# A change to a kernel

A Trainium2 kernel in raw Bass. Each change is traced through the code before it is run; then its result is given, and at the end why.

## The inputs

From the reference program:

~~~python
D_MODEL = 1024
BATCH = 1
SEQ = 512
DEPTH = 2
N_MIXERS = 2
HEAD_DIM_A = 64
DIL_GROUPS = ((128, 1), (512, 4), (2048, 16))
HEADS_PER_GROUP_A = 6
N_HEADS_A = HEADS_PER_GROUP_A * len(DIL_GROUPS)
WIDTH_A = N_HEADS_A * HEAD_DIM_A
N_BUCKETS = 32
T5_MAX_DISTANCE = 1024
N_HEADS_B = 16
QK_NOPE_DIM = 64
QK_ROPE_DIM = 32
V_HEAD_DIM = 64
Q_LORA_RANK = 256
KV_LORA_RANK = 128
WIDTH_B = N_HEADS_B * V_HEAD_DIM
IN_B = Q_LORA_RANK + KV_LORA_RANK + QK_ROPE_DIM + WIDTH_B
ROPE_THETA = 10000.0
Q_BLOCK = 128
DEPTH_A = (DEPTH + N_MIXERS - 1) // N_MIXERS
DEPTH_B = DEPTH // N_MIXERS
DEEPNORM_ALPHA = (2.0 * DEPTH) ** 0.25
DEEPNORM_BETA = (8.0 * DEPTH) ** -0.25
LN_EPS = 1e-5
RMS_EPS = 1e-6
NEG_INF = -1e30
N_META = 16
D_RNN = D_MODEL
LRU_HEADS = 16
LRU_HEAD_DIM = D_RNN // LRU_HEADS
CONV_A = 4
LRU_C = 8.0
D_CONV = D_MODEL
CONV_B = 3
N_GROUPS = 4
EXPERTS_PER_GROUP = 8
N_EXPERTS = N_GROUPS * EXPERTS_PER_GROUP
TOP_K = 2
D_EXPERT = D_MODEL // 2
BLK = 128
def setup_inputs(seed=0):
    out = dict(first_inputs(seed))
    for name, value in second_inputs(seed + 1).items():
        if name != "x":
            out[name + "_2"] = value
    return out
def setup_inputs(seed=0):
    import zlib
    import numpy as np
    out = dict(_drawn_inputs(seed))
    spreads = {}
    factors = {'c': 2.848,
     'rel_bias': 8.0,
     'ada_b': 8.0,
     'a_w_in': 4.845,
     'a_w_out': 6.33,
     'b_w_in': 2.958,
     'b_q_norm': 8.0,
     'b_w_uq': 8.0,
     'b_kv_norm': 8.0,
     'b_w_out': 2.967,
     'lru_conv_b_2': 3.353,
     'lru_b_a_2': 41.419,
     'lru_b_i_2': 21.352,
     'moe_b_group_2': 5.532,
     'moe_b_expert_2': 17.858}
    for name, (base, spread) in spreads.items():
        noise = np.random.default_rng([zlib.crc32(name.encode()), seed]).standard_normal(out[name].shape)
        drawn = base * np.exp(spread * noise) if base else spread * noise
        out[name] = __import__('jax').numpy.asarray(drawn.astype(out[name].dtype))
    for name, factor in factors.items():
        out[name] = (out[name] * factor).astype(out[name].dtype)
    return out
~~~

## The kernel

This version passes the check below. Parts that the changes do not touch are left out, as marked.

~~~python
from collections import deque
from contextlib import ExitStack
import numpy as np
import concourse.bass as bass
from concourse import mybir
F32 = mybir.dt.float32
BF16 = mybir.dt.bfloat16
I32 = mybir.dt.int32
U32 = mybir.dt.uint32
ALU = mybir.AluOpType
ACT = mybir.ActivationFunctionType
AX = mybir.AxisListType
P = 128
D = 1024
DC = D // P
S = 512
NT = S // P
META = 16
TM = META + S
GROUPS = 3
HPG = 6
HD = 64
WA = GROUPS * HPG * HD
GW = HPG * HD
GC = GW // P
NB = 32
# ... lines 27 to 33 left out
SCALE_B = float(QW) ** -0.5
# ... lines 35 to 55 left out
def bucket(rel):
    half, exact = NB // 2, NB // 4
# ... lines 58 to 61 left out
def constants():
    d = 255 - np.arange(2 * 256)
    sel = np.zeros((NB + 1, GROUPS, 512), np.float32)
    for g, dil in enumerate(DILS):
# ... lines 66 to 70 left out
        for i in range(512):
            sel[bucket(rel[i]) if ok[i] else NB, g, i] = 1.0
    heads = np.zeros((HPG, GC, P), np.float32)
# ... lines 74 to 81 left out
FIRST_MODS = (0, 2, 1, 3)
# ... lines 83 to 89 left out
def plan_slabs():
    out = [("ada", 0, s) for s in FIRST_MODS]
# ... lines 92 to 150 left out
    after = [[order[i - 1]] if i else [] for i in range(len(order))]
    if hold:
        after[1:4] = [], [order[0]], [order[1], order[2]]
    return after
def with_router(out, l, order, hold=False):
    j = []
    for t, done_ in zip(order, routers_after(order, hold)):
        j += [f"{out}_{t}"] + [f"router{l}_{s}" for s in done_]
# ... lines 159 to 166 stand in the diff
    j += [f"fac_{c}" for c in range(9)]
    j += [f"outA_{t}" for t in range(NT)]
    j += [f"lat_{c}" for c in range(3)] + ["kr4", "rms0", "rms1", "lat_3"] + ["gateb1", "sgB_0", "sgB_1"] + [f"vB_{t}" for t in range(NT)]
    j += ["qr_0", "kn_0", "qn_0", "kn_2", "qn_2"]
    j += [f"sgB_{c}" for c in range(2, DC)]
    for h in range(4, HB, 2):
        j += [f"qr_{h}"] * (h % 4 == 0) + [f"kn_{h}", f"qn_{h}"]
    j += [f"outB_{t}" for t in range(NT)]
# ... lines 175 to 186 left out
for _i, (_l, _s) in enumerate(LATE_MODS):
    FILL_A.setdefault(MOD_AT[_i], []).append(f"mod{_l}_{_s}")
# ... lines 189 to 197 left out
UNITS_A = [(0, 2 * c + i, n) for c in range(GC) for n in range(NT) for i in range(2)] + \
    [(g, h, None) for g in (1, 2) for h in range(HPG)]
# ... lines 200 to 205 left out
def build(nc, a, out):
    with ExitStack() as ctx:
        def sb(name, shape, dt=F32):
            return ctx.enter_context(nc.sbuf_tensor(name, shape, dt))
        def sem(name):
            return ctx.enter_context(nc.semaphore(name))
# ... lines 212 to 217 left out
        before = sb("before", [P, P], BF16)
# ... lines 219 to 222 left out
        mod = sb("mod", [P, 2, 24])
# ... lines 224 to 228 left out
        negm = sb("negm", [P, GROUPS, NT, HPG])
        den = arena[:, 25472:25472 + GROUPS * NT * HPG].rearrange("p (g t h) -> p g t h", g=GROUPS, t=NT)
# ... lines 231 to 239 left out
        order_i = mod[0:NE].rearrange("p l n -> p (l n)")[:, 0:1].bitcast(I32)
        over_i = sb("over_i", [1, NOVER + 1], I32)
        gates = arena[:, 25584:25594].rearrange("p (k t) -> p k t", k=2)
        ps = ctx.enter_context(nc.psum_tensor("ps", [P, 8, 512], F32))
# ... lines 244 to 246 left out
        HT = at(6144, DC * TM).rearrange("p (c t) -> p c t", t=TM)
# ... lines 248 to 251 left out
        bias0 = at(R0 + 9216, HPG * 384).rearrange("p (h j) -> p h j", j=384)
        bias12 = [at(R0 + 11520 + 768 * g, HPG * P).rearrange("p (h j) -> p h j", j=P) for g in range(2)]
        scores_sb = [at(R0 + 13056 + 512 * i, 512) for i in range(3)]
        pt_a = [at(4608, 512), at(R0 + 14592, 512), lnp[:, 1, 0:512], lnp[:, 1, 512:D]]
        x_first = at(qkv_at[1], NT * D).rearrange("p (t d) -> p t d", d=D)
# ... lines 257 to 277 left out
        oT_b = HT[:, :, META:TM]
# ... lines 279 to 336 left out
        brow = at(R0 + 256, 1536).rearrange("p (g i) -> p g i", g=3)
        bsel = at(R0 + 1792, 1536).rearrange("p (g i) -> p g i", g=3)
        relb = at(R0 + 3328, 18)
        hsel = lnp[0:HPG, 0, 0:GC * P].rearrange("p (c f) -> p c f", f=P)
# ... lines 341 to 345 left out
        bvec = dram("bias_vectors", [HPG, 3, 512])
        x1_d = dram("x1_rows", [S, D])
        h_d = [dram(f"h_rows{l}", [(TM, S)[l], D]) for l in range(2)]
        ya_d = [dram(f"assignment_rows{l}", [2 * (TM, S)[l], D]) for l in range(2)]
        ya_half = [y.rearrange("r (h d) -> (r h) d", h=2) for y in ya_d]
        slab_landed = [sem(f"slab_landed{i}") for i in range(SLABS)]
        proj_done = sem("proj_done")
        proj_free = [sem(f"proj_free{i}") for i in range(2)]
        prow_set, prow_in = sem("prow_set"), sem("prow_in")
        consts_in, numbers_set, hot_ready = sem("consts_in"), sem("numbers_set"), sem("hot_ready")
        rot_in = sem("rot_in")
        meta_back = sem("meta_back")
        fold_meta_set = sem("fold_meta_set")
        x_in, meta_in, x_back, x1_out, x1_back = (sem(n) for n in ("x_in", "meta_in", "x_back", "x1_out", "x1_back"))
        pool_own, pool_set = sem("pool_own"), sem("pool_set")
        vec_own, act_own = sem("vec_own"), sem("act_own")
        csilu_ready, mod_row, mod_sum = sem("csilu_ready"), sem("mod_row"), sem("mod_sum")
        diag_ready = sem("diag_ready")
        turned = sem("turned")
        turn_copied = [sem(f"turn_copied{h}") for h in range(2)]
        bvec_out, toep_in = sem("bvec_out"), sem("toep_in")
        scores_ready, scores_read = sem("scores_ready"), sem("scores_read")
        max_ready, probs_ready = sem("max_ready"), sem("probs_ready")
        pt_ready, pt_copied, pv_done, o_copied = (sem(n) for n in ("pt_ready", "pt_copied", "pv_done", "o_copied"))
        factors_ready, yT_ready, silu_ready = sem("factors_ready"), sem("yT_ready"), sem("silu_ready")
# ... lines 371 to 401 left out
        def tokens(tile):
            return slice(0, META) if tile == 4 else slice(META + P * tile, META + P * (tile + 1))
# ... lines 404 to 414 left out
        def taken(eng, name):
            eng.wait_ge(proj_free[JOB[name] % 2], JOB[name] // 2 + 1)
        def ht_wait(eng, k):
            for h in range(2):
                eng.wait_ge(turn_copied[h], TURNED[(k, 3)] + 1)
        def turn_scales(k, t, c):
            if k < 2:
                m = mod[:, 0, :] if k == 0 else fold1[:].rearrange("p i c -> p (i c)")
# ... lines 423 to 433 left out
        def turn_bank(n, h):
            return ps[:, 4 + 2 * (n % 2) + h, :]
        def done(eng, name):
            eng.wait_ge(proj_done, JOB[name] + 1)
# ... lines 438 to 457 left out
        def consumed(turn):
# ... lines 459 to 462 left out
            last = {
                "ada": lambda: f"mod{l}_{s}",
                "win_a": lambda: f"qkv{s[1]}_{(2, 5, 9)[s[0]]}" if s[0] < 3 else f"sgA_{3 * s[1] + 2}",
# ... lines 466 to 517 left out
        def _(sp):
            def dense(turn):
                if PREV[turn] is not None:
                    sp.wait_ge(*consumed(PREV[turn]))
                src = source(*STREAM[turn])
                sp.dma_start(shaped(turn, src.shape[1], src.shape[2]), src).then_inc(slab_landed[SLOT[turn]], 16)
            def experts(l):
                chosen, first = {}, TURN[("expert", l, (0, 0))]
                for _, _, (at_, w) in expert_stream(l):
                    turn = TURN[("expert", l, (at_, w))]
                    if (at_, w) == (FIXED, 0):
                        sp.wait_ge(order_ready, l + 1)
                    if at_ < FIXED:
                        chosen[at_] = at_
                    elif w == 0:
                        chosen[at_] = sp.value_load(order_i[RANK[at_]:RANK[at_] + 1, 0:1], min_val=0, max_val=NE - 1)
                    if PREV[turn] is not None:
                        sp.wait_ge(*consumed(PREV[turn]))
                    if turn == first + RING:
                        sp.wait_ge(*((yT_ready, DC) if l == 0 else (comb_done, COMBINED[(3, 3)] + 1)))
                    if turn == first + RING + 1:
                        done(sp, f"router{l}_3")
                    if turn == first + RING + 2:
                        sp.wait_ge(h_out, 16 * (5 if l == 0 else 9))
                        sp.wait_ge(xe_landed[NPR * l % 2], 16 * (NPR * l // 2 + 1))
                    sp.dma_start(expert_slab(turn, w), expert_source(l, chosen[at_], w)).then_inc(slab_landed[SLOT[turn]], 16)
# ... lines 544 to 547 left out
                sp.wait_ge(y_ready, NBS * (l + 1))
                sp.wait_ge(route_ready, l + 1)
                n_over = sp.value_load(over_i[0:1, NOVER:NOVER + 1], min_val=0, max_val=NOVER)
                with sp.If(n_over > 0):
                    for j in range(NOVER):
                        with sp.If(n_over > j):
                            if j:
                                sp.wait_ge(o["y"], j)
                            e = sp.value_load(over_i[0:1, j:j + 1], min_val=0, max_val=NE - 1)
                            for w in range(3):
                                sp.dma_start(expert_slab(base + w, w), expert_source(l, e, w)).then_inc(o["w"], 16)
                            sp.wait_ge(o["out"], 16 * (j + 1))
                        with sp.Else():
                            sp.nop()
                with sp.Else():
                    sp.nop()
                for par in range(2):
                    sp.wait_ge(yo_sent[par], SENT(l, par))
                for t in ((4, 0, 1, 2, 3), range(NT))[l]:
                    r = rows_of(t)
                    sp.dma_start(yin[t][0:r], ya_d[l][2 * P * t:2 * P * t + 2 * r, :].rearrange("(p k) d -> p k d", k=2))\
# ... lines 569 to 578 stand in the diff
                sp.wait_ge(yin_in[t], 16)
            for turn in range(e0 + 3 * NE + 2, e1):
                dense(turn)
            experts(1)
        @block.tensor
        def _(pe):
            count = [0]
            def begin(name, ahead=0):
                n = count[0] + ahead
                assert JOBS[n] == name, (JOBS[n], name)
                if n >= 2:
                    pe.wait_ge(proj_free[n % 2], n // 2)
                return ps[:, 2 * (n % 2), :], ps[:, 2 * (n % 2) + 1, :]
            def end(ins):
                ins.then_inc(proj_done, 1)
                count[0] += 1
            def product(dst, pairs):
                for i, (w, m) in enumerate(pairs):
                    ins = pe.matmul(dst, w, m, start=i == 0, stop=i == len(pairs) - 1)
                return ins
            def turn_tile(k, t):
                n = TURNED[(k, t)]
                r = rows_of(t)
                src = x_first if k == 0 else X
                for h in range(2):
                    if n >= 2:
                        pe.wait_ge(turn_copied[0], n - 1)
                        pe.wait_ge(turn_copied[1], n - 1)
                    if (k - 1, t) in LN:
                        pe.wait_ge(normed, 2 * LN[(k - 1, t)] + 1 + h)
                    b = turn_bank(n, h)
                    for c in range(4):
                        f = P * (4 * h + c)
                        ins = pe.transpose(b[:, r * c:r * c + r], src[0:r, t, f:f + P], ident[0:r, 0:r])
                    ins.then_inc(turned, 1)
            def out_and_turn(k, order, out_tile, router=None, early=(), hold=False):
                after = routers_after(order, hold)
                for i, t in enumerate(order):
                    out_tile(t, (lambda: turn_tile(k, order[i - (2 if hold and i == 2 else 1)])) if i > hold else None)
# ... lines 618 to 620 left out
                    if hold and i == 2:
                        turn_tile(k, order[1])
                if early:
                    start_early(early, k)
                turn_tile(k, order[-1])
                if router:
                    router(order[-1])
            def router(l):
                def tile(t):
                    n = TURNED[((3, 5)[l], t)]
                    for h in range(2):
                        pe.wait_ge(turn_copied[h], n + 1)
                    pe.wait_ge(rw_in, 16 * 8)
                    b0, _ = begin(f"router{l}_{t}")
                    end(product(b0[0:rows_of(t), 0:36], [(HT[:, k, tokens(t)], rw[:, l, k, :]) for k in range(DC)]))
# ... lines 636 to 638 left out
            def chunk(banks, w, cols_, moving, m, lo, hi):
                for b, (s0, s1) in [(banks[0], moving)] if isinstance(moving[0], int) else zip(banks, moving):
                    c0, c1 = max(s0, lo), min(s1, hi)
                    if c0 < c1:
                        ins = product(b[0:m, c0 - s0:c1 - s0], [(w[:, k, cols_], HT[:, k, c0:c1]) for k in range(DC)])
                return ins
            def start_early(jobs, k, t=2, lo=0, hi=SPLIT):
                for h in range(2):
                    pe.wait_ge(turn_copied[h], TURNED[(k, t)] + 1)
                for i, (name, turn, w, cols_, moving) in enumerate(jobs):
                    if lo == 0:
                        landed(pe, turn)
                        started[name] = begin(name, i)
                    chunk(started[name], w, cols_, moving, P, lo, hi)
            def feature_major(name, w, cols_, moving, m=P):
                lo = SPLIT if name in started else 0
                banks = started.pop(name) if name in started else begin(name)
                end(chunk(banks, w, cols_, moving, m, lo, TM))
# ... lines 657 to 664 left out
            def start_out(name, ahead, tile, y, parts, made=None):
                started[name] = begin(name, ahead)
# ... lines 667 to 671 left out
            def token_major(name, tile, y, parts, middle=None):
                n = len(parts)
                ks = range(n - 1 if name in started else 0, n)
                b0, b1 = started.pop(name) if name in started else begin(name)
# ... lines 676 to 680 left out
                end(out_products(b1, 1, tile, y, parts, ks))
            def modulation(l, s):
                acc = slab(TURN[("ada", l, s)])[:, 0:512]
                pe.wait_ge(mod_sum, 6 * l + s + 1)
                b0, _ = begin(f"mod{l}_{s}")
                for m in range(4):
                    ins = pe.matmul(b0[:, m:m + 1], acc[:, P * m:P * (m + 1)], ones[:, 0:1], start=True, stop=True)
                end(ins)
            def gate_rows(l):
                pe.wait_ge(diag_ready, l + 1)
                b0, b1 = begin(f"gateb{l}")
                product(b0, [(ones[:], gate_b[:, 0:512])])
                end(product(b1, [(ones[:], gate_b[:, 512:1024])]))
            pe.wait_ge(pool_set, 3)
            pe.wait_ge(prow_in, 16 * 14)
            b0, _ = begin("params")
# ... lines 697 to 707 stand in the diff
                if i == 0:
                    pe.wait_ge(csilu_ready, 1)
                landed(pe, turn)
                b0, b1 = begin(name, ahead)
                for k in range(DC):
                    h = k % 2
                    ins = pe.matmul(b0[64 * h:64 * h + 64, :], csilu[:, 1, k:k + 1].to_broadcast([P, 64]), w[:, k, :],
                                    start=k < 2, stop=k >= DC - 2)
                ins.then_inc(mod_row, 1)
                return b1
            def mod_columns(i, b1):
                pe.wait_ge(mod_sum, i + 1)
                for m in range(4):
                    ins = pe.matmul(b1[:, 2 * m:2 * m + 2], mod_rows[i][:, P * m:P * (m + 1)], ident[:, 0:P:64], start=True, stop=True)
                end(ins)
            into = mod_product(0, 0)
            for i in range(1, 4):
# ... lines 725 to 737 stand in the diff
                t = 0 if i < 3 else 1 if i < 6 else 2
                turn = TURN[("win_a", 0, (t, g))]
                landed(pe, turn)
                w = shaped(turn, DC, GW)
                if t < 2:
                    c = i - 3 * t
                    feature_major(f"qkv{g}_{i}", w, slice(P * c, P * (c + 1)), WHOLE)
                else:
                    n = i - 6
                    b0, _ = begin(f"qkv{g}_{i}")
                    lhs = [(HT[:, k, META + P * n:META + P * (n + 1)] if g == 0 else
                            HT[:, k, META + n:TM:4]) for k in range(DC)]
                    end(product(b0[:, 0:GW], [(lhs[k], w[:, k, :]) for k in range(DC)]))
# ... lines 751 to 754 left out
            def rows_job(name):
                g = int(name[-1])
                pe.wait_ge(probs_ready, (24, 30, 36)[g])
                b0, _ = begin(name)
                for n in range(NT):
                    ins = pe.transpose(b0[0:HPG, P * n:P * (n + 1)], (negm if name[0] == "n" else den)[:, g, n, :], ident[:])
                end(ins)
            def scores_a(u):
                g, h, n = UNITS_A[u]
                if h == 0 and (n or 0) == 0:
                    taken(pe, f"qkv{g}_8")
                    taken(pe, f"qkv{g}_9")
# ... lines 767 to 781 left out
            def turn_probs(u, sp, width):
# ... lines 783 to 786 left out
                for i in range(width // P):
                    ins = pe.transpose(b[:, P * i:P * (i + 1)], sp[u % 3][:, P * i:P * (i + 1)], ident[:])
                ins.then_inc(pt_ready, 1)
            def pv_a(u):
# ... lines 791 to 795 left out
                o = ps[:, (7, 3)[pair % 2], :]
                if g == 0:
                    k0, k1 = max(0, n - 1), min(NT, n + 2)
                    terms = [(P * n, k, P * (k - k0), k == k0, k == k1 - 1) for k in range(k0, k1)]
                else:
                    terms = [(P * k, k, P * k, True, True) for k in range(NT)]
                for q, k, p, first, last in terms:
                    for i in range(2):
                        ins = pe.matmul(o[64 * i:64 * i + 64, q:q + P], v_g[g][:, k, HD * (h + i):HD * (h + i + 1)],
# ... lines 805 to 811 stand in the diff
                    scores_a(u)
                for name in FILL_A.get(u, []):
                    if name[:3] == "qkv":
                        qkv(int(name[3]), int(name[5:]))
                    elif name[:3] == "mod":
                        modulation(int(name[3]), int(name[5:]))
                    elif name == "gateb0":
                        gate_rows(0)
                    elif name[:-1] in ("negmax", "den"):
# ... lines 821 to 832 left out
            for c in range(9):
                b0, _ = begin(f"fac_{c}")
                end(product(b0, [(hsel[:, c % 3, :], rows_m[0:HPG, c // 3, :])]))
# ... lines 836 to 850 left out
            b0, _ = begin("kr4")
            for k in range(DC):
                i = ROPE * (k % 4)
                ins = pe.matmul(b0[i:i + ROPE, :], w[:, k, 3 * P:3 * P + ROPE], HT[:, k, META:TM], start=k < 4, stop=k >= 4)
            end(ins)
            pe.wait_ge(lat_sq, 3)
            b0, _ = begin("rms0")
            end(product(b0, [(ones[:], sgB[:, 0, :]), (ones[:], sgB[:, 1, :])]))
            b0, _ = begin("rms1")
            end(product(b0, [(ones[:], sgB[:, 2, :])]))
            pe.wait_ge(fold4_set, 1)
            taken(pe, "kr4")
            b0, _ = begin("lat_3")
            end(product(b0[0:ROPE, :], [(fold4, kr_parts)]))
# ... lines 865 to 878 left out
            for t in range(NT):
                b0, b1 = begin(f"vB_{t}")
                for h, b in enumerate((b0, b1)):
                    ins = pe.matmul(b, latB[:, 2, P * t:P * (t + 1)], wv[:, 8 * h:8 * h + 8, 1, :], start=True, stop=True)
                end(ins)
            def q_parts(name, h, heads, lo, hi):
                b0, _ = begin(name)
# ... lines 886 to 890 left out
                end(ins)
            def keys(h):
                if h % 4 == 0:
                    q_parts(f"qr_{h}", h, 4, NOPE, QW)
                b0, _ = begin(f"kn_{h}")
                for i in range(2):
                    ins = pe.matmul(b0[64 * i:64 * i + 64, :], wv[:, h + i, 0, :], latB[:, 2, :], start=True, stop=True)
                end(ins)
# ... lines 899 to 905 left out
            def scores_b(u):
                h, t = unit_b(u)
                U = NUA + u
# ... lines 909 to 920 left out
            def pv_b(u, ks):
                h, t = unit_b(u)
                U = NUA + u
# ... lines 924 to 955 left out
            pe.wait_ge(meta_in, 16)
            turn_tile(2, 4)
# ... lines 958 to 962 left out
            def lru_gates(c):
                pe.wait_ge(bd_in[c % 2], 16 * 4 * (c // 2 + 1))
                pe.wait_ge(xc_ready, c + 1)
                for i, name in enumerate(("ra", "ri")):
                    b0, b1 = begin(f"{name}_{c}")
                    for h, b in enumerate((b0, b1)):
                        ins = pe.matmul(b[:, 0:264], wa_bd[:, c % 2, i, :], xcs[c % 2][:, 264 * h:264 * h + 264], start=True, stop=True)
                    end(ins)
# ... lines 971 to 982 left out
            meta_banks = begin("metaC")
# ... lines 984 to 989 left out
            def meta_out():
                taken(pe, "metaC")
                pe.wait_ge(fold_meta_set, 1)
                b0, b1 = begin("outC_4")
                pe.matmul(b0[0:META, :], fold_meta, meta_parts[:, 0:512], start=True, stop=True).then_inc(half_out, 1)
                end(pe.matmul(b1[0:META, :], fold_meta, meta_parts[:, 512:D], start=True, stop=True))
# ... lines 996 to 998 left out
            start_out("outC_0", 1, 0, lambda k: yT[:, k, tokens(0)], parts_c)
            pe.wait_ge(yT_ready, DC)
            end(meta_part(DC - 1))
            out_and_turn(3, ORDER_C, lambda t, middle: token_major(f"outC_{t}", t, lambda k: yT[:, k, tokens(t)], parts_c, middle)
                         if t != 4 else meta_out(),
                         router(0), hold=True)
            def route(l):
                tiles = range(5 if l == 0 else 4)
                pe.wait_ge(onehot_ready, l + 1)
                b0, _ = begin(f"ranks{l}")
                for t in tiles:
                    product(b0[:, NE * t:NE * (t + 1)], [(before[:], ohb[:, t, :])] + [(ones_h[:], ohb[:, s, :]) for s in range(t)])
                end(product(b0[:, 160:192], [(ones_h[:], ohb[:, s, :]) for s in tiles]))
                pe.wait_ge(above_ready, l + 1)
                b0, _ = begin(f"order{l}")
                end(product(b0[:, 0:NE], [(ones_h[0:NE, :], above[0:NE, :])]))
                b0, _ = begin(f"table{l}")
# ... lines 1016 to 1022 left out
                end(ins)
# ... lines 1024 to 1122 left out
            turn_tile(4, 4)
            turn_tile(4, 0)
            turn_tile(4, 1)
            start_early(first, 4, 0, 0, META + P)
            turn_tile(4, 2)
            start_early(first, 4, 1, META + P, HALVES[1][0])
            turn_tile(4, 3)
# ... lines 1130 to 1158 left out
        def job_bank(name, n=512):
            return ps[:, bank(name), 0:n]
# ... lines 1161 to 1169 left out
        def _(act):
# ... lines 1171 to 1176 left out
            def free(ins, name):
                ins.then_inc(proj_free[JOB[name] % 2], 1)
# ... lines 1179 to 1183 left out
            act.dma_start(bsel[0:NB + 1, :, :], a["bucket_sel"]).then_inc(consts_in, 16)
            act.dma_start(hsel, a["head_sel"]).then_inc(consts_in, 16)
            act.dma_start(relb[0:NB, :], a["rel_bias"]).then_inc(consts_in, 16)
            taken(act, "params")
            act.activation(csilu[:, 0, :], cols[:, PROWS["c"]:PROWS["c"] + DC], ACT.Tanh, scale=0.5).then_inc(lam_a, 1)
            act.wait_ge(lam_b, 1)
            mark(act.activation(lamc[:, 1, :], lamc[:, 0, :], ACT.Exp, scale=-1.0))
            settle()
            act.activation(lamc[:, 2, :], lamc[:, 1, :], ACT.Ln, bias=1.0).then_inc(lam_a, 1)
            def turn_copy(k, t):
                n = TURNED[(k, t)]
                r = rows_of(t)
                for h in range(2 if turned_whole(k, t) else 1):
                    act.wait_ge(turned, 2 * n + 1 + h)
                    src = turn_bank(n, h)
                    for c in range(4):
                        scale, bias = turn_scales(k, t, 4 * h + c)
                        ins = act.activation(HT[:, 4 * h + c, tokens(t)], src[:, r * c:r * (c + 1)], ACT.Identity, bias=bias, scale=scale)
                        if c < 3:
                            mark(ins)
                    ins.then_inc(turn_copied[h], 1)
# ... lines 1205 to 1219 left out
            def sums(t):
# ... lines 1221 to 1227 left out
                mark(act.activation(spec[:, o + 12:o + 13], spec[:, o:o + 1], ACT.Copy, scale=1.0 / D))
                mark(act.activation(spec[:, o + 1:o + 2], spec[:, o:o + 1], ACT.Copy, scale=-1.0 / D))
                settle()
                act.activation(squared, x, ACT.Square, bias=spec[:, o + 1:o + 2], accum_out=spec[:, o + 2:o + 3]).then_inc(squares_ready, 1)
            def deviation(l, t):
                n = LN[(l, t)]
                act.wait_ge(var_ready, n + 1)
                r, o = rows_of(t), 32 * (n % 2)
                act.activation(spec[0:r, o + 15:o + 16], spec[0:r, o + 14:o + 15], ACT.Sqrt).then_inc(sd_ready, 1)
                if l == 3:
                    m = COMBINED[(l, t)]
# ... lines 1239 to 1266 stand in the diff
                if i == 0 and g == 2:
                    act.wait_ge(pv_done, 24)
                if i < 6:
                    dst = (q_g if i < 3 else k_g)[g][:, i % 3, :]
                    src = job_bank(name)
                    if g:
                        dst, src = tiles4(dst), by_residue(src)
                    free(act.activation(dst, src, ACT.Copy), name)
                else:
                    free(act.activation(v_g[g][:, i - 6, :], job_bank(name, GW), ACT.Copy), name)
            def silu_tanh(name, dst, n=512):
                done(act, name)
                act.activation(dst, job_bank(name, n), ACT.Tanh, scale=0.5).then_inc(silu_ready, 1)
# ... lines 1280 to 1287 left out
            for u in range(NUA + 1):
                if u < NUA:
                    g, h, n = UNITS_A[u]
                    act.wait_ge(max_ready, u + 1)
                    sp = scores_sb[u % 3]
                    if g == 0:
                        w = P * (min(NT, n + 2) - max(0, n - 1))
                        act.activation(sp[:, 0:w], sp[:, 0:w], ACT.Exp, bias=negm[:, 0, n, h:h + 1],
                                       accum_out=den[:, 0, n, h:h + 1]).then_inc(probs_ready, 1)
                    else:
                        for n in range(NT):
                            t = slice(P * n, P * (n + 1))
                            ins = act.activation(sp[:, t], sp[:, t], ACT.Exp, bias=negm[:, g, n, h:h + 1],
# ... lines 1301 to 1304 left out
                for name in FILL_A.get(u, []):
                    if name[:3] == "qkv":
# ... lines 1307 to 1314 left out
            act.activation(at(R0 + 9216, 3 * S)[0:HPG, :], at(R0 + 9216, 3 * S)[0:HPG, :], ACT.Exp).then_inc(fac_exp, 1)
# ... lines 1316 to 1318 left out
            for c in range(3):
                done(act, f"lat_{c}")
                act.activation(sgB[:, c, :], job_bank(f"lat_{c}"), ACT.Square).then_inc(lat_sq, 1)
            done(act, "kr4")
            free(act.activation(kr_parts, job_bank("kr4"), ACT.Copy), "kr4")
# ... lines 1324 to 1331 left out
            act.wait_ge(x1_out, 64)
            for t in range(NT):
                done(act, f"vB_{t}")
                free(act.activation(halves(vB[:, t, :]), job_pair(f"vB_{t}"), ACT.Copy), f"vB_{t}")
            def pair_out(name, to, h):
                done(act, name)
                if h >= 4:
                    act.wait_ge(scores_ready, NUA + 8 * (h // 2 - 1))
                mark(act.activation(to[h % 4][0:NOPE, :], job_bank(name)[0:NOPE, :], ACT.Copy))
                settle()
                free(act.activation(to[h % 4 + 1][0:NOPE, :], job_bank(name)[NOPE:P, :], ACT.Copy), name)
            def keys_out(h):
                if h % 4 == 0:
                    done(act, f"qr_{h}")
                    act.wait_ge(qr_ready, h)
                    free(act.activation(q_rope, job_bank(f"qr_{h}"), ACT.Copy), f"qr_{h}")
# ... lines 1348 to 1359 left out
            for u in range(NUB + 2):
                if u < NUB:
                    U = NUA + u
                    act.wait_ge(max_ready, U + 1)
                    act.wait_ge(pt_ready, U - 2)
                    act.activation(scores_sb[U % 3], ps[:, 4 + U % 2, :], ACT.Exp, bias=nmax[:, 4 + U % 4:5 + U % 4],
                                   scale=SCALE_B, accum_out=dsum[:, U % 4:U % 4 + 1]).then_inc(scores_read, 1)
# ... lines 1367 to 1377 left out
            def lru_decay(c):
                if c >= 2:
                    act.wait_ge(yT_ready, c - 1)
                for name, dst, hbias in ((f"ra_{c}", sT, 0), (f"ri_{c}", gx, 1)):
                    done(act, name)
                    free(act.activation(halves(dst[:, c % 2, :]), job_pair(name, 264), ACT.Tanh, scale=0.5,
                                        bias=half_b[:, hbias, c:c + 1]), name)
                taken(act, f"ra_{c}")
                mark(act.activation(root[:, c % 2, :], sT[:, c % 2, :], ACT.Tanh, scale=lamc[:, 0, c:c + 1], bias=lamc[:, 0, c:c + 1]))
                settle()
                act.activation(sT[:, c % 2, :], sT[:, c % 2, :], ACT.Exp, scale=lamc[:, 1, c:c + 1], bias=lamc[:, 1, c:c + 1])\
                   .then_inc(s_ready, 1)
                act.activation(root[:, c % 2, :], root[:, c % 2, :], ACT.Sqrt, scale=-1.0).then_inc(root_ready, 1)
            for c in range(DC):
                done(act, f"uy_{c}")
# ... lines 1393 to 1396 left out
                act.activation(tB, tB, ACT.Tanh, scale=GELU_C).then_inc(gelu_th, 1)
                done(act, f"ux_{c}")
                if c:
                    act.wait_ge(xc_ready, c)
                free(act.activation(halves(upad[:, 3:TM + 3]), job_pair(f"ux_{c}", 264), ACT.Copy), f"ux_{c}")
# ... lines 1402 to 1404 left out
            done(act, "metaC")
            free(act.activation(halves(meta_parts), job_pair("metaC"), ACT.Copy), "metaC")
            normed_and_turned(3, 2, ORDER_C, lag=1)
            def xet_copy(l, j):
# ... lines 1409 to 1413 left out
                for c in range(last):
                    ins = act.activation(xeT[J % 2][:, c, 0:n], turned_pair(n)[:, c, :], ACT.Identity, scale=row_cols[:, l, 0, c:c + 1],
                                         bias=row_cols[:, l, 1, c:c + 1])
# ... lines 1417 to 1419 left out
            def gate_tanh(B):
# ... lines 1421 to 1423 left out
                act.activation(zg[B % 2], ps[:, 2 + B % 2, 0:256], ACT.Tanh, scale=0.5).then_inc(tanh_ready, 1)
# ... lines 1425 to 1429 left out
            def experts(l):
# ... lines 1431 to 1444 left out
                with act.If(n_over > 0):
                    for j in range(NOVER):
                        with act.If(n_over > j):
                            act.wait_ge(o["xt"], j + 1)
                            for c in range(DC):
                                act.activation(xeT[0][:, c, 0:CAP], turned_pair(CAP)[:, c, :], ACT.Identity,
                                               scale=row_cols[:, l, 0, c:c + 1], bias=row_cols[:, l, 1, c:c + 1]).then_inc(o["xc"], 1)
                            act.wait_ge(o["g"], j + 1)
                            act.activation(zg[0], ps[:, 2, 0:256], ACT.Tanh, scale=0.5).then_inc(o["t"], 1)
# ... lines 1454 to 1471 left out
            for c in range(DC):
                done(act, f"cg_{c}")
                if c >= 2:
                    taken(act, f"cv_{c - 2}")
                free(act.activation(halves(cgs[c % 2]), job_pair(f"cg_{c}", 257), ACT.Copy), f"cg_{c}")
# ... lines 1477 to 1484 left out
        def _(vec):
# ... lines 1486 to 1494 left out
            def free(ins, name):
                ins.then_inc(proj_free[JOB[name] % 2], 1)
            done(vec, "params")
            free(vec.tensor_copy(cols[:, 0:NROWS], job_bank("params", NROWS)), "params")
            done(vec, "taps")
            free(vec.tensor_copy(cols[:, SC0:LN0 + LNROWS], job_bank("taps", 24 + LNROWS)), "taps")
            taken(vec, "params")
            taken(vec, "taps")
# ... lines 1503 to 1524 left out
            def modulation(l, s):
                name = f"mod{l}_{s}"
                done(vec, name)
                o = PROWS["ada_b"] + 24 * l + 4 * s
                free(vec.scalar_tensor_tensor(mod[:, l, 4 * s:4 * s + 4], job_bank(name, 4), 1.0 if s in (2, 3) else 0.0,
                                              cols[:, o:o + 4], ALU.add, ALU.add), name)
            def turn_copy(k, t):
                n = TURNED[(k, t)]
                r = rows_of(t)
                vec.wait_ge(turned, 2 * n + 2)
                if k == 4:
                    vec.wait_ge(turn_copied[1], n)
                src = turn_bank(n, 1)
                for c in range(4):
                    scale, bias = turn_scales(k, t, 4 + c)
                    ins = vec.tensor_scalar(HT[:, 4 + c, tokens(t)], src[:, r * c:r * (c + 1)], scale, bias, ALU.mult, ALU.add)
                    if c < 3:
                        mark(ins)
                ins.then_inc(turn_copied[1], 1)
# ... lines 1544 to 1591 left out
            def logits(l):
                def tile(t):
                    r, name = rows_of(t), f"router{l}_{t}"
                    done(vec, name)
                    mark(vec.tensor_tensor(lg[0:r, t, 0:NG], job_bank(name)[0:r, 0:NG], rb[0:r, l, 0:NG], ALU.add))
                    free(vec.tensor_tensor(lg[0:r, t, 8:40], job_bank(name)[0:r, NG:36], rb[0:r, l, NG:36], ALU.add), name)
# ... lines 1598 to 1603 left out
                settle()
                step(vec.memset(lg[:, :, NG:8], NEG))
            def gate_diagonals(l):
                for c in range(DC):
                    ins = vec.tensor_scalar(gate_b[:, P * c:P * (c + 1)], ident[:], mod[:, l, 16 + c:17 + c], None, ALU.mult)
                    if c < DC - 1:
                        mark(ins)
                ins.then_inc(diag_ready, 1)
# ... lines 1612 to 1620 stand in the diff
            def mod_columns(i):
                s = FIRST_MODS[i]
                name, o = f"mod0_{s}", PROWS["ada_b"] + 4 * s
                done(vec, name)
                m = mod[:, 0, 4 * s:4 * s + 4]
                step(vec.tensor_reduce(m, ps[:, bank(name) + 1, 0:8].rearrange("p (m j) -> p m j", j=2), AX.X, ALU.add))
                free(vec.scalar_tensor_tensor(m, m, 1.0 if s in (2, 3) else 0.0, cols[:, o:o + 4], ALU.add, ALU.add), name)
            def first_turn_copy(t):
# ... lines 1629 to 1636 stand in the diff
                        mark(ins)
                ins.then_inc(turn_copied[1], 1)
            mod_copy(0)
            for i in range(1, 4):
                mod_copy(i)
                mod_columns(i - 1)
# ... lines 1643 to 1650 stand in the diff
                if u == 0:
                    vec.wait_ge(toep_in, 16 * 3)
                if u >= 3:
                    vec.wait_ge(pt_ready, u - 2)
                b, sp = ps[:, 4 + u % 2, :], scores_sb[u % 3]
                if g == 0:
                    k0, k1 = max(0, n - 1), min(NT, n + 2)
                    w = P * (k1 - k0)
                    o = P * (k0 - n + 1)
                    vec.scalar_tensor_tensor(sp[:, 0:w], b[:, 0:w], HD ** -0.5, backwards(bias0[:, h, 384 - o - w:384 - o]), ALU.mult, ALU.add)\
                       .then_inc(scores_read, 1)
                    vec.wait_ge(scores_read, u + 1)
                    vec.tensor_reduce(negm[:, 0, n, h:h + 1], sp[:, 0:w], AX.X, ALU.max, negate=True).then_inc(max_ready, 1)
                else:
                    vec.scalar_tensor_tensor(tiles4(sp), tiles4(b), HD ** -0.5, spread(backwards(bias12[g - 1][:, h, :]), 1, NT),
                                             ALU.mult, ALU.add).then_inc(scores_read, 1)
                    vec.wait_ge(scores_read, u + 1)
                    vec.tensor_reduce(negm[:, g, :, h], tiles4(sp), AX.X, ALU.max, negate=True).then_inc(max_ready, 1)
# ... lines 1669 to 1675 left out
            def silu_times(name, dst, k):
                vec.wait_ge(silu_ready, k + 1)
                free(vec.scalar_tensor_tensor(dst, dst, 1.0, job_bank(name), ALU.add, ALU.mult), name)
            def rows_copy(name):
                g = int(name[-1])
                done(vec, name)
                src, d = job_bank(name)[0:HPG, :], (rows_m if name[0] == "n" else rows_d)[0:HPG, g, :]
                if g:
                    src, d = tiles4(src), by_residue(d)
                free(vec.tensor_copy(d, src), name)
# ... lines 1686 to 1691 left out
            for u in range(NUA + 2):
# ... lines 1693 to 1698 left out
                for name in FILL_A.get(u, []):
# ... lines 1700 to 1702 left out
                    elif name[:3] == "mod":
# ... lines 1704 to 1724 left out
            m_, d_, t_, s_ = rows_m[0:HPG], rows_d[0:HPG], rows_t[0:HPG, :], rows_s[0:HPG, :]
# ... lines 1726 to 1738 left out
            for c in range(9):
# ... lines 1740 to 1742 left out
                done(vec, f"fac_{c}")
                free(vec.tensor_tensor(oT_a[:, c, :], oT_a[:, c, :], job_bank(f"fac_{c}"), ALU.mult), f"fac_{c}")
# ... lines 1745 to 1768 left out
            def half_of(name, h):
                if h:
                    done(vec, name)
# ... lines 1772 to 1774 left out
            def gated_residual(l, t, name, h):
                s = slice(512 * h, 512 * h + 512)
                ins = vec.tensor_tensor(ztmp[:, s], half_of(name, h), gate_b[:, s], ALU.mult)
                if h:
                    free(ins, name)
# ... lines 1780 to 1784 left out
            def residual(l, t, name, h):
# ... lines 1786 to 1789 left out
                if h:
                    free(ins, name)
# ... lines 1792 to 1796 left out
            step(vec.tensor_tensor(fold1[:], mod[:, 1, 8:16].rearrange("p (i c) -> p i c", i=1).to_broadcast([P, 2, DC]),
                                   cols[:, LN0:LN0 + LNROWS].rearrange("p (i l c) -> p i l c", i=2, c=DC)[:, :, 0, :], ALU.mult))
            step(vec.tensor_tensor(fold1[:, 1, :], fold1[:, 1, :], mod[:, 1, 0:8], ALU.add))
            vec.wait_ge(x_back, 16)
# ... lines 1801 to 1803 left out
            for c in range(3):
                name = f"lat_{c}"
                done(vec, name)
                vec.wait_ge(lat_sq, c + 1)
                free(vec.tensor_copy(latB[:, c, :], job_bank(name)), name)
            SWAP = [(i + 16) % 32 for i in range(32)]
            vec.wait_ge(rot_in, 16)
            for i, width in enumerate((QL, KVL)):
                done(vec, f"rms{i}")
                free(vec.tensor_scalar(tmp_b[i], job_bank(f"rms{i}"), 1.0 / width, RMS_EPS, ALU.mult, ALU.add), f"rms{i}")
            done(vec, "lat_3")
            free(vec.tensor_copy(krB[0:ROPE, :], job_bank("lat_3")[0:ROPE, :]), "lat_3")
# ... lines 1816 to 1865 left out
            vec.wait_ge(x1_back, 16)
# ... lines 1867 to 1880 left out
            for c in range(DC):
                name = f"uy_{c}"
                done(vec, name)
# ... lines 1884 to 1887 left out
                free(vec.scalar_tensor_tensor(halves(yT[:, c, :]), halves(tB), 1.0, job_pair(name, 264), ALU.add, ALU.mult), name)
# ... lines 1889 to 1902 left out
            def route(l):
# ... lines 1904 to 1908 left out
                done(vec, name)
                b = job_bank(name)
# ... lines 1911 to 1923 left out
                done(vec, f"order{l}")
                free(vec.tensor_copy(rank, job_bank(f"order{l}", NE)), f"order{l}")
# ... lines 1926 to 1940 left out
                free(vec.tensor_tensor(T_, c, spread(full, 1, nt), ALU.is_ge), name)
# ... lines 1942 to 1965 left out
                done(vec, name)
                step(vec.tensor_copy(slot_tok, job_bank(name, NBLK)))
# ... lines 1968 to 1970 left out
                free(vec.tensor_copy(emptied, job_bank(name, NBLK)), name)
# ... lines 1972 to 2071 left out
            for c in range(DC):
                z = zpad[c % 2]
                taken(vec, f"cg_{c}")
                done(vec, f"cv_{c}")
                free(vec.tensor_tensor(halves(z), halves(cgs[c % 2]), job_pair(f"cv_{c}", 257), ALU.mult), f"cv_{c}")
# ... lines 2077 to 2082 left out
                done(vec, f"bg_{c}")
                free(vec.tensor_tensor(y, y, job_bank(f"bg_{c}"), ALU.mult), f"bg_{c}")
# ... lines 2085 to 2096 left out
        def _(pool):
# ... lines 2098 to 2113 left out
            pool.memset(relb[NB:NB + 1, :], NEG).then_inc(prow_set, 1)
            pool.wait_ge(prow_set, 1)
# ... lines 2116 to 2128 left out
            landed(pool, TURN[("ada", 0, FIRST_MODS[-1])])
            pool.dma_start(bvec, brow[0:HPG, :, :]).then_inc(bvec_out, 16)
            pool.wait_ge(bvec_out, 16)
            pool.dma_start(bias0, bass.AP(bvec.tensor, 0, [[1, P], [1536, HPG], [1, 384]])).then_inc(toep_in, 16)
            for g in (1, 2):
                pool.dma_start(bias12[g - 1], bass.AP(bvec.tensor, 512 * g + P, [[1, P], [1536, HPG], [1, P]])).then_inc(toep_in, 16)
# ... lines 2135 to 2140 left out
            def affine(l, t):
# ... lines 2142 to 2145 left out
                pool.wait_ge(turned, 2 * TURNED[(l + 1, 3 if l == 3 else t)] + 2)
# ... lines 2147 to 2150 left out
            done(pool, "fac_8")
            load_lnp(0)
            pool.wait_ge(pv_done, NUA)
            pool.dma_start(X[:, 0:NT, :], a["x"][0].rearrange("(t p) d -> p t d", p=P)).then_inc(x_back, 16)
            pool.wait_ge(factors_ready, 1)
            pool.wait_ge(lnp_in, 32)
            for t in range(NT):
                affine(0, t)
                pool.dma_start(x1_d[P * t:P * (t + 1), :], X[:, t, :]).then_inc(x1_out, 16)
# ... lines 2160 to 2169 left out
            pool.wait_ge(x1_out, 64)
            pool.dma_start(X[:, 0:NT, :], x1_d.rearrange("(t p) d -> p t d", p=P)).then_inc(x1_back, 16)
            pool.dma_start(meta_x[0:META, :], a["meta_tokens_2"]).then_inc(meta_in, 16)
            def load_bd(c):
                if c >= 2:
                    done(pool, f"ri_{c - 2}")
# ... lines 2176 to 2316 left out
~~~

## The check

Each version is built for the chip and then run in the instruction-level simulator with its race detector on. The run must end, and the outputs must be finite and agree with the reference within bounds. A version can fail by a data race, a semaphore race, a deadlock, NaN or inf, wrong values, a read of memory that it has not written, or a refusal by the build. The simulator fills memory that was never written with NaN and refuses most reads of bytes that still belong to an earlier tile.

## Change 1, to the kernel above

~~~diff
--- before.py
+++ after.py
@@ -159,8 +159,8 @@
     return j + [f"router{l}_{order[-1]}", f"ranks{l}", f"order{l}", f"table{l}"]
 ORDER_C = (0, 4, 1, 2, 3)
 def plan_jobs():
-    j = ["params", "taps"] + [f"toep{g}" for g in range(3)] + [f"mod0_{s}" for s in FIRST_MODS]
-    j += [f"qkv0_{i}" for i in range(10)]
+    j = ["params", "taps"] + [f"mod0_{s}" for s in FIRST_MODS]
+    j += ["qkv0_0"] + [f"toep{g}" for g in range(3)] + [f"qkv0_{i}" for i in range(1, 10)]
     for u in range(36):
         j += FILL_A.get(u, [])
     j += ["negmax2", "den2", "sgA_7", "sgA_8"]
@@ -569,10 +569,11 @@
                       .then_inc(yin_in[t], 16)
             load_params(sp, PARAMS[:5])
             e0, e1 = TURN[("expert", 0, (0, 0))], TURN[("expert", 1, (0, 0))]
-            for turn in range(2):
+            for turn in range(4):
                 dense(turn)
-            sp.dma_start(x_first, a["x"][0].rearrange("(t p) d -> p t d", p=P)).then_inc(x_in, 16)
-            for turn in range(2, e0):
+            for t in (0, 2):
+                sp.dma_start(x_first[:, t:t + 2, :], a["x"][0, P * t:P * (t + 2), :].rearrange("(t p) d -> p t d", p=P)).then_inc(x_in, 16)
+            for turn in range(4, e0):
                 dense(turn)
             experts(0)
             for t in range(5):
@@ -697,11 +698,6 @@
             end(pe.transpose(b0[:, 0:NROWS], prow[0:NROWS, :], ident[0:NROWS, 0:NROWS]))
             b0, _ = begin("taps")
             end(pe.transpose(b0[:, 0:24 + LNROWS], prow2[0:24 + LNROWS, :], ident[0:24 + LNROWS, 0:24 + LNROWS]))
-            pe.wait_ge(consts_in, 48)
-            pe.wait_ge(prow_set, 1)
-            for g in range(3):
-                b0, _ = begin(f"toep{g}")
-                end(product(b0[0:HPG, :], [(relb[0:NB + 1, HPG * g:HPG * (g + 1)], bsel[0:NB + 1, g, :])]))
             def mod_product(i, ahead):
                 name, turn = f"mod0_{FIRST_MODS[i]}", TURN[("ada", 0, FIRST_MODS[i])]
                 w = shaped(turn, DC, 512)
@@ -725,13 +721,10 @@
                 then = mod_product(i, 1)
                 mod_columns(i - 1, into)
                 into = then
-                if i == 2:
-                    pe.wait_ge(x_in, 16)
-                    turn_tile(0, 0)
-                    turn_tile(0, 1)
             mod_columns(3, into)
-            turn_tile(0, 2)
-            turn_tile(0, 3)
+            for t in range(NT):
+                pe.wait_ge(x_in, 16 * (1 + t // 2))
+                turn_tile(0, t)
             def qkv(g, i):
                 if g == 0 and i == 0:
                     ht_wait(pe, 0)
@@ -805,7 +798,13 @@
                                         pt_a[(u + i) % 4][:, p:p + P], start=first, stop=last)
                         if k == terms[-1][1]:
                             ins.then_inc(pv_done, 1)
-            for i in range(10):
+            qkv(0, 0)
+            pe.wait_ge(consts_in, 48)
+            pe.wait_ge(prow_set, 1)
+            for g in range(3):
+                b0, _ = begin(f"toep{g}")
+                end(product(b0[0:HPG, :], [(relb[0:NB + 1, HPG * g:HPG * (g + 1)], bsel[0:NB + 1, g, :])]))
+            for i in range(1, 10):
                 qkv(0, i)
             for u in range(NUA + 2):
                 if u < NUA and u % 2 == 0:
@@ -1239,28 +1238,19 @@
                     act.wait_ge(scale_ready, m + 1)
                     act.activation(X[0:r, t, :], X[0:r, t, :], ACT.Identity, scale=spec[0:r, o + 16:o + 17],
                                    bias=spec[0:r, o + 17:o + 18]).then_inc(normed, 2)
-            def first_turn_copy(t, h):
+            def first_turn_copy(t):
                 n = TURNED[(0, t)]
-                act.wait_ge(turned, 2 * n + 1 + h)
+                act.wait_ge(turned, 2 * n + 1)
                 for c in range(4):
-                    k = 4 * h + c
-                    if h and c == 3:
-                        act.wait_ge(turn_copied[1], n)
-                    ins = act.activation(HT[:, k, tokens(t)], turn_bank(n, h)[:, P * c:P * (c + 1)], ACT.Identity,
-                                         bias=mod[:, 0, k:k + 1], scale=mod[:, 0, 8 + k:9 + k])
+                    ins = act.activation(HT[:, c, tokens(t)], turn_bank(n, 0)[:, P * c:P * (c + 1)], ACT.Identity,
+                                         bias=mod[:, 0, c:c + 1], scale=mod[:, 0, 8 + c:9 + c])
                     if c < 3:
                         mark(ins)
-                ins.then_inc(turn_copied[h], 1)
+                ins.then_inc(turn_copied[0], 1)
             taken(act, "mod0_0")
             taken(act, "mod0_2")
-            first_turn_copy(0, 0)
-            first_turn_copy(1, 0)
-            taken(act, "mod0_1")
-            taken(act, "mod0_3")
-            first_turn_copy(0, 1)
-            first_turn_copy(2, 0)
-            first_turn_copy(2, 1)
-            first_turn_copy(3, 0)
+            for t in range(NT):
+                first_turn_copy(t)
             def qkv_out(g, i):
                 name = f"qkv{g}_{i}"
                 done(act, name)
@@ -1612,9 +1602,6 @@
             def gate_copy(l):
                 done(vec, f"gateb{l}")
                 free(vec.tensor_copy(halves(gate_b[:]), job_pair(f"gateb{l}")), f"gateb{l}")
-            for g in range(3):
-                done(vec, f"toep{g}")
-                free(vec.tensor_copy(brow[0:HPG, g, :], job_bank(f"toep{g}")[0:HPG, :]), f"toep{g}")
             def mod_copy(i):
                 vec.wait_ge(mod_row, i + 1)
                 vec.tensor_copy(mod_rows[i], job_bank(f"mod0_{FIRST_MODS[i]}")).then_inc(mod_sum, 1)
@@ -1629,8 +1616,6 @@
                 n = TURNED[(0, t)]
                 vec.wait_ge(turned, 2 * n + 2)
                 for c in range(4):
-                    if c == 3:
-                        vec.wait_ge(turn_copied[1], n)
                     ins = vec.tensor_scalar(HT[:, 4 + c, tokens(t)], turn_bank(n, 1)[:, P * c:P * (c + 1)], mod[:, 0, 12 + c:13 + c],
                                             mod[:, 0, 4 + c:5 + c], ALU.mult, ALU.add)
                     if c < 3:
@@ -1643,8 +1628,11 @@
             mod_columns(3)
             taken(vec, "mod0_1")
             taken(vec, "mod0_3")
-            first_turn_copy(1)
-            first_turn_copy(3)
+            for t in range(NT):
+                first_turn_copy(t)
+            for g in range(3):
+                done(vec, f"toep{g}")
+                free(vec.tensor_copy(brow[0:HPG, g, :], job_bank(f"toep{g}")[0:HPG, :]), f"toep{g}")
             def scores_max_a(u):
                 g, h, n = UNITS_A[u]
                 vec.wait_ge(scores_ready, u + 1)
~~~

### Trace

1. Hunks in order.
   - `plan_jobs`: the three `toep` jobs move from before the `mod0` jobs to after `qkv0_0`. This changes job numbers and PSUM bank parity.
   - Sync queue: four slabs are issued before x. The single x DMA becomes two DMAs into `x_first[:, 0:2]` and `x_first[:, 2:4]`, both incrementing `x_in` by 16.
   - PE: the toep block, with its `consts_in` and `prow_set` waits, leaves its old place.
   - PE: the turns of tiles 0 to 3 all follow `mod_columns(3, into)`, each waiting `x_in` at 16 or 32.
   - PE: `qkv(0, 0)`, then toep, then `qkv(0, 1..9)`.
   - ScalarE: `first_turn_copy` handles only half 0, for four tiles.
   - VectorE: the toep copies leave their old place, the `turn_copied[1]` wait goes, half 1 is copied for four tiles, and the toep copies come after.

2. Job numbering. The old list has params 0, taps 1, toep 2-4, mods 5-8, qkv0_0 9. The new list has params 0, taps 1, mods 2-5, qkv0_0 6, toep 7-9, qkv0_1 10. The PE issue order is params, taps, `mod_product(0, 0)` (n=2), `mod_product(1, 1)` (count 2, n=3), columns of 0, `mod_product(2, 1)` (count 3, n=4), and so on, then qkv0_0, toep, qkv0_1. The assertion `JOBS[n] == name` therefore holds for the printed calls.

3. Can a begin wait for ever? Job 2 needs `proj_free[0] >= 1`, which params supplies. Job 3 needs `proj_free[1] >= 1`, which taps supplies. Job 4 needs `proj_free[0] >= 2`: VectorE frees mod0_0 in `mod_columns(0)`, after `mod_copy(1)`, which needs only the second product. That product was issued before. Job 6 needs `proj_free[0] >= 3`, from mod0_1. Job 7 needs `proj_free[1] >= 3`, from mod0_3. Job 8 needs `proj_free[0] >= 4`, from ScalarE's release of qkv0_0. Job 9 needs toep0 freed and job 10 needs toep1 freed. VectorE reaches those copies after its four tile copies, which depend only on turns the PE issued earlier. No cycle appears.

4. Are increments of one `proj_free` unordered where ScalarE and VectorE now alternate? Job 6 is freed by ScalarE and job 8 by VectorE. VectorE waits for `done(vec, "toep1")`, and the PE started that job only after `proj_free[0] >= 4`. The increments are chained.

5. Do the first copies read finished `mod` columns? ScalarE half 0 reads columns 0-3 and 8-11, from s=0 and s=2. `taken(act, "mod0_0")` is `proj_free[0] >= 2` and `taken(act, "mod0_2")` is `proj_free[1] >= 2`, matching jobs 2 and 3. VectorE half 1 reads columns 4-7 and 12-15, from s=1 and s=3. Its waits on jobs 4 and 5 become 3 and 3. Both halves are covered.

6. Turn banks. For n=0 and n=1 the banks are 4,5 and 6,7. For n=2 the PE waits for both `turn_copied` at 1, and for n=3 at 2. Each engine increments its own semaphore four times, once per tile, on the last of four instructions. The removed wait `vec.wait_ge(turn_copied[1], n)` ordered increments that came from two engines; now only VectorE increments index 1 here, and its queue is strict FIFO by the Trainium skill page on TensorE. The final count is 4, and `ht_wait(pe, 0)` asks for `TURNED[(0, 3)] + 1` = 4. This closes.

7. Toep operands. `relb` and `bsel` are still guarded by `consts_in` 48, the total of the three printed DMAs, and by `prow_set` 1. `brow` is written under its old name. Pool's wait for `brow` and the placement of `q_g[0]` relative to `bsel` are in left-out lines, so an overlap there cannot be judged. `toep_in` is still awaited by VectorE before the first scores, and Pool's chain depends only on the toep copies issued earlier.

8. The x load. The producer is `for t in (0, 2): sp.dma_start(x_first[:, t:t + 2, :], ...).then_inc(x_in, 16)`. The sync queue has no wait between the two, so both can be in flight. The consumer is `pe.wait_ge(x_in, 16 * (1 + t // 2))`. For t=0 and t=1 it asks 16, and for t=2 and t=3 it asks 32. The slices and DRAM rows are right: t=0 covers rows 0-255 and t=2 covers rows 256-511.

9. Does `x_in >= 16` mean that the first half landed? Each DMA adds its 16 as up to 16 separate unit increments from SDMA engines that finish independently. If engines 0-7 finish both DMAs while engines 8-15 have finished neither, the count is 16 and the partitions of engines 8-15 in tiles 0 and 1 are still unwritten. The Trainium skill's DMA page describes this case: two DMAs in flight on one semaphore let a wait for the first be filled by early completions of the second, and issuing both on the same queue does not order their completion.

10. Does something else separate them? The PE also needs `landed` for the ada slabs before it arrives at the turns, but those slabs were issued before x on the sync queue and use other semaphores, so they order neither x DMA. The second x DMA does not wait for `x_in`, for a turn, or for any event after the first one. Waiting for 32 at t=2 is sound, since 32 is the full total; waiting for 16 at t=0 is not. The old code waited for 16 with one DMA on this semaphore, which was exact.

11. Three other printed groups with a shared semaphore, `consts_in` 48, `x1_out` 64 and `toep_in` 48, are awaited at their full total. The partial wait on two ungated DMAs is the new pattern.

12. Weighing. Job order, banks, copies and releases close on the printed lines. The remaining fault is the wait at 16 on `x_in`, which increments of either x DMA can meet. It exists at the first `turn_tile(0, 0)` on every schedule as an unordered pair, whether or not the bytes happen to arrive in time. The underlying stale read is a consequence of it. The forecast is a semaphore race report on `x_in`, ahead of any value fault.

Verdict before the run: it fails with a semaphore race (chance of passing: 7 in 100).

### Result

The version failed with a semaphore race.

~~~text
SemaphoreRace: PE (I-2264) waits for semaphore $120 x_in >= 16, which can be met by SP (I-61) (incremented it to 16) and also by SP (I-62) (incremented it to 32): on hardware the wait may pass after either.
~~~

## Trying a fix

Steps 8 and 9 found this fault. SP's I-61 and I-62 are the two x DMAs, and either one's increments can meet PE's wait for `x_in >= 16` before `turn_tile(0, 0)`. Each half needs its own count; a second semaphore keeps both loads ungated.

~~~diff
--- before.py
+++ after.py
@@ -358,4 +358,5 @@
         fold_meta_set = sem("fold_meta_set")
         x_in, meta_in, x_back, x1_out, x1_back = (sem(n) for n in ("x_in", "meta_in", "x_back", "x1_out", "x1_back"))
+        x_late = sem("x_late")
         pool_own, pool_set = sem("pool_own"), sem("pool_set")
         vec_own, act_own = sem("vec_own"), sem("act_own")
@@ -572,6 +573,6 @@
             for turn in range(4):
                 dense(turn)
-            for t in (0, 2):
-                sp.dma_start(x_first[:, t:t + 2, :], a["x"][0, P * t:P * (t + 2), :].rearrange("(t p) d -> p t d", p=P)).then_inc(x_in, 16)
+            for t, arrived in ((0, x_in), (2, x_late)):
+                sp.dma_start(x_first[:, t:t + 2, :], a["x"][0, P * t:P * (t + 2), :].rearrange("(t p) d -> p t d", p=P)).then_inc(arrived, 16)
             for turn in range(4, e0):
                 dense(turn)
@@ -724,5 +725,5 @@
             mod_columns(3, into)
             for t in range(NT):
-                pe.wait_ge(x_in, 16 * (1 + t // 2))
+                pe.wait_ge((x_in, x_late)[t // 2], 16)
                 turn_tile(0, t)
             def qkv(g, i):
~~~

Each wait at 16 now counts exactly one DMA: tiles 0 and 1 wait for `x_in`, tiles 2 and 3 for `x_late`. One more semaphore is used, likely within the 256 on the core, of which some are reserved. The main risk is a hidden fault: `q_g[0]` is now written before `bsel` and `relb` are read, and their relative places rest on left-out lines. A left-out user of `x_in` is less likely. Chance of passing: 76 in 100.

The patched version passed the check.

The run confirms that one semaphore per x DMA cures the fault in the simulator; nothing ran on a chip. Both loads stay ungated, and nothing of the change is given up. The build accepted the extra semaphore. The forecast's "`q_g[0]` is now written before `bsel` and `relb` are read" is too strong: toep0, job 7, waits only for mod0_3's release in `proj_free`; only toep1 and toep2 are ordered after the write to `q_g[0]`. Its remarks on placement and on other users of `x_in` guessed at left-out lines.

## Why change 1 failed

The deciding rule is on the Trainium skill's DMA page: a DMA's 16 counts engines that finish independently, so a wait below the combined total of two DMAs in flight proves neither. Before the change one DMA used `x_in`, so 16 could only mean that all of x had landed. A chip could be harmed: the page reports stale partitions in a trn2 test program of this pattern. Here `turn_tile(0, 0)` could transpose rows that have not landed.

The trace in hindsight. The forecast before the first run was right. Step 8 set the two ungated DMAs against the wait at 16, step 9 decided the case, and step 10 looked for another wait between the pair and found none. On recount, the job numbers in step 2 and the `proj_free` thresholds in steps 3 to 5 agree with the code, and so does the `turn_copied` total of 4 in step 6. One clause is too strong: step 7 says that Pool's chain depends only on the toep copies, but the printed `landed(pool, TURN[("ada", 0, FIRST_MODS[-1])])` makes it wait for an ada slab too. That slab is issued before x, so the step's conclusion is not changed. Step 7 also left open `brow` and where `q_g[0]` lies, which rest on left-out lines. The patched version leaves the job order and the toep move untouched and passes, so the check found no fault there.

To carry over. When one DMA is split into several on the same semaphore, check every wait below the combined total: unless the later DMA is issued only after that wait is met, or after the earlier DMA's full increment has arrived, give each part its own semaphore or wait for the combined total.
